# A change to a kernel

A Trainium2 kernel in raw Bass. Each change is traced through the code before it is run; then its result is given, and at the end why.

## The inputs

From the reference program:

~~~python
D_MODEL = 2048
BATCH = 1
SEQ = 256
DEPTH = 1
DEC_BATCH = 8
DEC_SEQ = 8
PAST_LEN = 2048
PAGE_SIZE = 128
MIX_WIDTH = D_MODEL
POOL_WIDTH = MIX_WIDTH // 2
POOL_WINDOWS = (2, 4, 8, 16)
POOL_GROUP = POOL_WIDTH // len(POOL_WINDOWS)
POOL_BUF = max(POOL_WINDOWS) - 1
RWKV_WIDTH = MIX_WIDTH - POOL_WIDTH
HEAD_DIM = 64
N_HEADS = RWKV_WIDTH // HEAD_DIM
DECAY_LORA = 64
AAA_LORA = 64
GATE_LORA = 160
SHIFT_WIDTH = 3 * RWKV_WIDTH + DECAY_LORA + AAA_LORA + GATE_LORA
PROJ_WIDTH = POOL_WIDTH + SHIFT_WIDTH
LNX_EPS = 64e-5
RMS_EPS = 1e-6
N_EXPERTS = 16
N_EXPERT_GROUPS = 4
EXPERTS_PER_GROUP = N_EXPERTS // N_EXPERT_GROUPS
TOP_K = 2
GROUP_SCORE_K = 2
D_EXPERT = D_MODEL // 2
MOE_BLOCK = 128
kernel_name = "hybrid_pool_rwkv7_moe_adaln_step"
~~~

The reference program's inputs, by name, type and shape:

~~~text
x_prompt: float32 [1, 256, 2048]
x_sample: float32 [8, 8, 2048]
state_wkv: float32 [1, 8, 16, 64, 64]
state_pool: float32 [1, 8, 15, 1024]
state_shift: float32 [1, 8, 3360]
c_prompt: float32 [1, 2048]
c_sample: float32 [8, 2048]
w_ada: float32 [1, 2048, 12288]
b_ada: float32 [1, 12288]
norm1_g: float32 [1, 2048]
norm2_g: float32 [1, 2048]
w_in: float32 [1, 2048, 4384]
w_pool: float32 [1, 4, 256, 256]
pool_scale: float32 [1, 1024]
mu_shift: float32 [1, 3360]
w0: float32 [1, 1024]
w2: float32 [1, 64, 1024]
a0: float32 [1, 1024]
a2: float32 [1, 64, 1024]
g2: float32 [1, 160, 1024]
k_k: float32 [1, 1024]
k_a: float32 [1, 1024]
r_k: float32 [1, 1024]
lnx_w: float32 [1, 1024]
lnx_b: float32 [1, 1024]
w_out: float32 [1, 2048, 2048]
w_router: float32 [2048, 16]
b_router: float32 [16]
w_gate: float32 [1, 16, 2048, 1024]
w_up: float32 [1, 16, 2048, 1024]
w_down: float32 [1, 16, 1024, 2048]
final_g: float32 [2048]
~~~

## The kernel

This version passes the check below. Parts that the changes do not touch are left out, as marked.

~~~python
from contextlib import ExitStack
import concourse.bass as bass
from concourse import mybir
from concourse.alu_op_type import AluOpType as ALU
ACT = mybir.ActivationFunctionType
AX = mybir.AxisListType
F32 = mybir.dt.float32
I32 = mybir.dt.int32
U32 = mybir.dt.uint32
P = 128
D = 2048
KT = D // P
NP_TOK, NB, NL = 256, 8, 8
T = NP_TOK + NB * NL
TILES = [(0, 128), (128, 128), (256, 64)]
# ... lines 16 to 24 left out
C = 64
# ... lines 26 to 43 left out
def at(first, n=1):
    return slice(first, first + n) if isinstance(first, int) else bass.ds(first, n)
def earlier(eng, sem, turns, each=1):
    if not isinstance(turns, int) or turns > 0:
        eng.wait_ge(sem, turns * each)
# ... lines 49 to 70 left out
def build(nc, A, O):
    ctx = ExitStack()
    with ctx:
# ... lines 74 to 80 left out
        PS = ctx.enter_context(nc.psum_tensor("PS", [P, 8, 512], F32))
        ident = sb("ident", [P, P])
        eps = sb("eps", [P, 2])
        PT = sb("PT", [P, P])
# ... lines 85 to 113 left out
        past_pe, past_ve, past_pool = (sem(n) for n in "past_pe past_ve past_pool".split())
# ... lines 115 to 122 left out
def phase_a(nc, A, O, sb, sem, sc, G):
    PS, ident, eps, PT, bT, adaT, silT = (G[k] for k in "PS ident eps PT bT adaT silT".split())
    hT, wbuf, abuf, sprevT, spT, onesb, onesd, asum = (G[k] for k in "hT wbuf abuf sprevT spT onesb onesd asum".split())
    w_in, w_ada4, ld_w, ld_wide, wide, wo = (G[k] for k in "w_in w_ada4 ld_w ld_wide wide wo".split())
    part = [v.rearrange("p k n -> p (k n)")[:, 0:UNIT].rearrange("p (k n) -> p k n", k=4)
            for v in (abuf[:, 0], abuf[:, 1], G["catT"])]
    with ExitStack() as es:
        x = sb("x_a", [P, 3, D], scope=sc)
        junk = sb("junk", [P, D], scope=sc)
        crow = sb("crow", [NC9, D], scope=sc)
# ... lines 133 to 141 left out
        ld_c, ld_s, ld_p, ld_b, ld_pool = (sem(n, sc) for n in "ld_c ld_s ld_p ld_b ld_pool".split())
        ld_a = [sem(f"ld_a{j}", sc) for j in range(3)]
        hlo_ok, w1_done = (sem(n, sc) for n in "hlo_ok w1_done".split())
        id_ready, prow_zero, cs_ready = (sem(n, sc) for n in "id_ready prow_zero cs_ready".split())
        t_par, t_c, t_s, t_pool, t_x, x_evac, ada_mm, ada_used = (
            sem(n, sc) for n in "t_par t_c t_s t_pool t_x x_evac ada_mm ada_used".split())
        ada_copied, ada_red, par_ev, c_ev, sq_done, sqrt_done, xs_done, gp_seq, ve_seq, sil_a, x_evac2 = (
            sem(n, sc) for n in "ada_copied ada_red par_ev c_ev sq_done sqrt_done xs_done gp_seq ve_seq sil_a x_evac2".split())
        block = es.enter_context(nc.Block())
        @block.sync
        def _(sp):
# ... lines 153 to 162 left out
            rows = [("mu_shift", 0, 0, 24)] + [(n, 24 + 8 * k, 0, 8) for k, n in enumerate(
# ... lines 164 to 180 left out
        def _(act):
            for i, (t0, n) in enumerate(TILES):
# ... lines 183 to 190 left out
            for i, (t0, n) in enumerate(TILES):
# ... lines 192 to 196 left out
            for i, (t0, n) in enumerate(TILES):
                nc.scalar.activation(ss2[0:n, i:i + 1], ss[0:n, i:i + 1], ACT.Sqrt, bias=eps[0:n, 0:1],
                                     scale=1.0 / D).then_inc(sqrt_done, 1)
            for k in range(0, KT, 2):
                act.wait_ge(t_x, k + 1)
                nc.scalar.copy(hT[:, k, :], PS[:, 4 + k % 4, 0:T]).then_inc(x_evac, 1)
        @block.gpsimd
        def _(pool):
            nc.gpsimd.memset(eps[:, 0:1], RMS_EPS)
            nc.gpsimd.memset(eps[:, 1:2], LNX_EPS).then_inc(gp_seq, 1)
            nc.gpsimd.memset(ident[:, :], 0.0).then_inc(gp_seq, 1)
            pool.wait_ge(gp_seq, 2)
            nc.gpsimd.affine_select(out=ident[:, :], in_=ident[:, :], compare_op=ALU.not_equal, fill=1.0, base=0,
# ... lines 210 to 217 left out
        def _(pe):
            pe.wait_ge(id_ready, 1)
            pe.wait_ge(cs_ready, 1)
            for k in range(KT):
                m = nc.tensor.transpose(PS[:, 0, k * NC9:(k + 1) * NC9], crow[:, k * P:(k + 1) * P],
                                        ident[0:NC9, 0:NC9])
# ... lines 224 to 236 left out
            def turn(i):
                pe.wait_ge(ada_copied, i + 1)
                ada_turn(nc, PS[:, 3, :], asum, ident).then_inc(ada_mm, 1)
# ... lines 240 to 255 left out
            nc.tensor.transpose(PS[:, 1, 0:NROW], prow[0:NROW, :], ident[0:NROW, 0:NROW])
            pe.wait_ge(ld_b, 16)
            nc.tensor.transpose(PS[:, 1, P:P + NADA], brow[:, :], ident[0:NADA, 0:NADA]).then_inc(t_par, 1)
            pe.wait_ge(ld_s, 16)
            for j in range(27):
                n = min(P, SH - j * P)
                m = nc.tensor.transpose(PS[0:n, 2, j * NB:(j + 1) * NB], srow[:, j * P:j * P + n],
                                        ident[0:NB, 0:NB])
            m.then_inc(t_s, 1)
            pe.wait_ge(ld_pool, 16)
            for j in range(8):
                m = nc.tensor.transpose(PS[:, 4 + j // 4, (j % 4) * 120:(j % 4) * 120 + 120],
                                        poolrow[:, j * P:(j + 1) * P], ident[0:120, 0:120])
# ... lines 269 to 275 left out
            for k in range(KT):
                if k >= 4:
                    pe.wait_ge((x_evac, x_evac2)[k % 2], k // 2 - 1)
                for i, (t0, n) in enumerate(TILES):
                    m = nc.tensor.transpose(PS[:, 4 + k % 4, t0:t0 + n], x[0:n, i, k * P:(k + 1) * P],
                                            ident[0:n, 0:n])
# ... lines 282 to 292 left out
        def _(ve):
# ... lines 294 to 305 left out
            def ada_store(i):
# ... lines 307 to 312 left out
                rows = slice(GROUPS[i], GROUPS[i] + 8)
# ... lines 314 to 336 left out
            for i, (t0, n) in enumerate(TILES):
# ... lines 338 to 340 left out
            for i, (t0, n) in enumerate(TILES):
# ... lines 342 to 345 left out
            scales(slice(0, 8))
# ... lines 347 to 353 left out
            modulate(nc, ve, o, hT, gs, adaT[:, SH_A:SH_A + KT, :], done=hlo_ok, ks=(0, 4))
            ada_copy(2)
            ada_store(2)
            scales(slice(8, 16))
# ... lines 358 to 365 left out
def ada_turn(nc, psum, asum, ident):
    for m_ in range(4):
        m = nc.tensor.transpose(psum[:, m_ * P:(m_ + 1) * P], asum[:, m_ * P:(m_ + 1) * P], ident[:, :])
# ... lines 369 to 373 left out
def modulate(nc, ve, o, hT, gs, sh, here=None, done=None, ks=range(0, KT, 4)):
    for k0 in ks:
# ... lines 376 to 394 left out
def phase_b(nc, A, O, sb, sem, sc, G):
    PS, ident, eps, PT, bT, adaT, silT, catT = (G[k] for k in "PS ident eps PT bT adaT silT catT".split())
    hT, wbuf, abuf, sprevT, spT, onesb, onesd, asum = (
        G[k] for k in "hT wbuf abuf sprevT spT onesb onesd asum".split())
    w_in, w_ada, ld_w, ld_wide, wide, wo = (G[k] for k in "w_in w_ada ld_w ld_wide wide wo".split())
# ... lines 400 to 402 left out
    with ExitStack() as es:
        t = lambda name, shape, dt=F32: sb(name, shape, dt, scope=sc)
        s = lambda names: [sem(n, None if n in ("ld_lora", "ld_sraw", "out_w", "out_p") else sc)
                           for n in names.split()]
        EW = EXT + NB * EXTS
        sraw, s0t, sfin, sout = (t(n, [P, NB, C]) for n in "sraw s0t sfin sout".split())
# ... lines 409 to 414 left out
        kk, rn, ka, k2, rk, bv, tb, yw = (t(n, [P, T]) for n in "kk rn ka k2 rk bv tb yw".split())
# ... lines 416 to 428 left out
        sg, aa, gg, cs, cse = (t(n, [P, T]) for n in "sg aa gg cs cse".split())
        cx = ka
        mrow, mcol, mx = (v[:, 0:P].bitcast(I32) for v in (cs, gg, sg))
        lam, ilam, lame = (t(n, [P, T]) for n in "lam ilam lame".split())
# ... lines 433 to 439 left out
        abd, invt, zbd = (t(n, [P, NCH, 2, C]) for n in "abd invt zbd".split())
        inv = t("inv", [P, NCH, C])
        mask_a, gs_, sgy, a4 = (G[n] for n in "mask_a gs_ sgy a4".split())
# ... lines 443 to 450 left out
        (t_s0, s0_ev, l_q, l_a, l_g, lev, z_ev, z_done, pc_ok, t_ss, sq_ok, ss_ev, t_bs, rk_ok, bs_ev, bk_ok,
# ... lines 452 to 454 left out
         sh_ev, out_p, mix_ev, ptok_ev, ext_ok, ext_used, lzs_ok, lora_ok) = s(
            "t_s0 s0_ev l_q l_a l_g lev z_ev z_done pc_ok t_ss sq_ok ss_ev t_bs rk_ok bs_ev bk_ok "
# ... lines 457 to 468 left out
        half = [slice(C * h, C * h + C) for h in range(2)]
        cut = lambda x_: x_.rearrange("p (c t) -> p c t", t=C)
        def mix_out(act, g):
            act.wait_ge(t_pool, g + 1)
            for m_ in range(2):
                m = nc.scalar.activation(catT[:, 2 * g + m_, :], W[2 + m_][:, 0:T], ACT.Copy,
                                         scale=PT[:, R_PS + 2 * g + m_:R_PS + 2 * g + m_ + 1])
            m.then_inc(mix_ev, 1)
        def masks(ve, o):
            ve.wait_ge(k_iota, 6)
            tt, ts = nc.vector.tensor_tensor, nc.vector.tensor_scalar
# ... lines 480 to 483 left out
            o.did(ts(mf[:, :], mx[:, :], float(NL), None, ALU.is_lt))
# ... lines 485 to 488 left out
            for n in range(6):
                o.settle()
                o.did(ts(mf[:, 0:C], mx[:, 0:C], float(2 ** n), None, ALU.is_ge))
                o.did(ts(mg[:, 0:C], mx[:, 0:C], float(2 ** (n + 1)), None, ALU.is_lt))
# ... lines 493 to 498 left out
                o.did(ts(mg[:, 0:C], mask_p[:, 0:C], -1.0, 1.0, ALU.mult, ALU.add))
# ... lines 500 to 502 left out
            o.did(ts(bmask[:, :], bmask_i[:, :], 0.0, None, ALU.is_ge))
            o.did(ts(mg[:, 0:NB], bmask_i[:, :], float(NL), None, ALU.is_lt))
# ... lines 505 to 541 left out
        def _(pool):
            for x_ in (ext, rmask):
                nc.gpsimd.memset(x_ if x_ is ext else x_[:], 1.0 if x_ is rmask else 0.0).then_inc(p_own, 1)
            for g, w in enumerate(WIN):
# ... lines 546 to 564 left out
            for r in half:
                nc.gpsimd.tensor_copy(ident2[r, :], ident[r, r]).then_inc(p_own, 1)
                pool.wait_ge(p_own, 15 + (r is half[1]))
# ... lines 568 to 580 left out
            def pair(i, last):
# ... lines 582 to 586 left out
                for h, r in enumerate(half):
# ... lines 588 to 597 left out
                pool.wait_ge(sq_ok, i + 1)
# ... lines 599 to 635 left out
        def _(pe):
            def project(j, k, i):
# ... lines 638 to 640 left out
                for r in half:
# ... lines 642 to 645 left out
            def mixed(j, k, i):
# ... lines 647 to 651 left out
                for r in half:
# ... lines 653 to 662 left out
            def last_rows(q):
# ... lines 664 to 666 left out
                nc.tensor.transpose(PS[:, 3, (q % 4) * P:(q % 4 + 1) * P], plast[:, q % 2, :], ident[:, :]).then_inc(t_pt, 1)
# ... lines 668 to 717 left out
            def turn(i, ch):
                pe.wait_ge(a_cp, 2 * i + ch + 1)
                ada_turn(nc, PS[:, 3, :], asum, ident).then_inc(a_turn, 1)
            def pair(i, last):
# ... lines 722 to 732 left out
                for q in range(4):
                    m = nc.tensor.transpose(W[0][:, q * P:(q + 1) * P], sraw[:, 2 * q:2 * q + 2, :], ident[:, :])
# ... lines 735 to 742 left out
                pe.wait_ge(sq_ok, i + 1)
# ... lines 744 to 749 left out
                for c in range(NCH):
                    dst = W[1][:, c * P:(c + 1) * P] if c < 4 else W[3][:, P:2 * P]
                    m = nc.tensor.transpose(dst, vp[:, c * C:c * C + P], ident[:, :])
# ... lines 753 to 756 left out
                for c in range(NCH):
                    dst = W[2][:, c * P:(c + 1) * P] if c < 4 else W[3][:, 0:P]
                    m = nc.tensor.transpose(dst, bk[:, c].rearrange("p x t -> p (x t)"), ident[:, :])
# ... lines 760 to 771 left out
                def each(bank, left, right, start, stop):
                    for c in range(NCH):
                        for h, r in enumerate(half):
# ... lines 775 to 797 left out
                for b in range(NB):
                    for h, r in enumerate(half):
# ... lines 800 to 803 left out
                each(2, lambda c, h: mm[:, c, h, 1, :], lambda c, h: uv[:, c, half[h]], True, False)
                pe.wait_ge(sg_ev, i + 1)
                for h, r in enumerate(half):
                    m = nc.tensor.matmul(W[2][r, 4 * C:5 * C], sgy[:, 1, :], ident[:, r], start=False, stop=False,
                                         skip_group_check=True)
                m.then_inc(t_g, 1)
                for h, r in enumerate(half):
                    nc.tensor.matmul(W[3][r, 4 * C:5 * C], ident[:, r], sgy[:, 0, :], start=True, stop=False,
# ... lines 812 to 814 left out
                for c in range(4):
                    now = (0, 4) if c == 0 else (c,)
                    if c:
                        pe.wait_ge(st_ok, 4 * i + c)
                        for h, r in enumerate(half):
# ... lines 820 to 822 left out
                        for h, r in enumerate(half):
# ... lines 824 to 827 left out
                    for x_ in now:
                        for h, r in enumerate(half):
# ... lines 830 to 838 left out
                    for h, r in enumerate(half):
# ... lines 840 to 842 left out
                    for x_ in now:
                        for h, r in enumerate(half):
# ... lines 845 to 853 left out
                for h, r in enumerate(half):
# ... lines 855 to 867 left out
                nc.tensor.transpose(W[2][0:C, 0:P], st[:, :], ident[:, :])
                for q in range(4):
                    m = nc.tensor.transpose(W[1][:, q * P:(q + 1) * P], sfin[:, 2 * q:2 * q + 2, :], ident[:, :])
# ... lines 871 to 880 left out
            for j in range(27):
# ... lines 882 to 885 left out
                m = nc.tensor.transpose(PS[0:NC9, 3 + r // 4, (r % 4) * P:(r % 4) * P + n], zlast[0:n, j, :],
                                        ident[0:n, 0:n])
            m.then_inc(t_sh, 1)
        @block.scalar
        def _(act):
            act.wait_ge(k_zero, 1)
            for q in range(8):
# ... lines 893 to 898 left out
                nc.scalar.copy(ext_prompt(ext), bank[:, 0:NP_TOK])
                nc.scalar.copy(ext_sample(ext, 0, BUF), spT[:, q, :].rearrange("p (b l) -> p b l", l=BUF))
                nc.scalar.copy(ext_sample(ext), bank[:, NP_TOK:T].rearrange("p (b l) -> p b l", l=NL)
# ... lines 902 to 904 left out
                nc.scalar.copy(plast[:, q % 2, :], bank[:, T - P:T]).then_inc(pool_in, 1)
                act.wait_ge(pool_in, q + 1)
                act.sem_inc(pre_ev, 1)
                if q == 5:
                    act.wait_ge(t_pt, 4)
                    nc.scalar.copy(ptok[:, :], PS[:, 3, :]).then_inc(ptok_ev, 1)
# ... lines 911 to 915 left out
            nc.scalar.copy(ptok[:, :], PS[:, 3, :]).then_inc(ptok_ev, 1)
# ... lines 917 to 922 left out
            def pair(i, last):
                earlier(act, zl_ok, i)
                for j in (1, 0, 2):
                    act.wait_ge(wu[j], UBASE[j] + 1 + i)
                    nc.scalar.copy(z3[:, j, 1:1 + NP_TOK], PS[:, j, 0:NP_TOK])
                    nc.scalar.copy(z3[:, j, 1 + NP_TOK:ZW].rearrange("p (b l) -> p b l", l=ZS)[:, :, 1:ZS],
# ... lines 929 to 932 left out
                for b in range(2):
                    for h in range(2):
                        m = nc.scalar.copy(s0[C * h:C * h + C, :, b, :], w0[C * b:C * b + C, :, h, :])
# ... lines 936 to 944 left out
                nc.scalar.copy(gg[:, :], W[3][:, 0:T]).then_inc(lev, 1)
# ... lines 946 to 948 left out
                nc.scalar.activation(rn[:, :], rn[:, :], ACT.Exp, scale=-0.5).then_inc(ss_ev, 1)
                act.wait_ge(cs_ok, i + 1)
                nc.scalar.activation(ilam[:, :], cs[:, :], ACT.Exp, scale=DECAY).then_inc(e_ok, 1)
                nc.scalar.activation(lam[:, :], cs[:, :], ACT.Exp, scale=-DECAY).then_inc(e_ok, 1)
                act.wait_ge(cse_ok, i + 1)
                nc.scalar.activation(lame[:, :], cx[:, :], ACT.Exp, scale=-DECAY).then_inc(e_ok, 1)
                act.wait_ge(t_vt, i + 1)
                for h, r in enumerate(half):
                    v = half[1 - h]
                    nc.scalar.copy(uv[v, 0:4, r], W[1].rearrange("p (c j) -> p c j", j=P)[v, :, r])
                    m = nc.scalar.copy(uv[v, 4, r], W[3][v, P + C * h:P + C * h + C])
# ... lines 960 to 962 left out
                nc.scalar.copy(asum[:, :], PS[:, 3, :]).then_inc(a_cp, 1)
                act.wait_ge(t_tok, i + 1)
                nc.scalar.copy(bkt[:, :, :].rearrange("p c j -> p (c j)"), span(2, 5 * P)).then_inc(tok_ev, 1)
                for n in range(1, LEVELS + 1):
                    act.wait_ge(t_z, 6 * i + n + 1)
                    for h, r in enumerate(half):
                        m = nc.scalar.copy(zbd[r, :, h, :], cut(W[3][r, 0:T]))
                    m.then_inc(z_cp, 1)
                act.wait_ge(t_sg, i + 1)
                nc.scalar.copy(sgy[:, :, :].rearrange("p x t -> p (x t)"), W[3][:, 0:P]).then_inc(sg_ev, 1)
                for c in range(4):
                    now = slice(0, 5, 4) if c == 0 else slice(c, c + 1)
                    act.wait_ge(t_g, 4 * i + c + 1)
                    nc.scalar.copy(gs_[:, now, :], cut(W[2][:, 0:T])[:, now, :]).then_inc(g_ev, 1)
                    act.wait_ge(t_u, 4 * i + c + 1)
                    nc.scalar.copy(uv[half[1], now, half[1]], cut(W[0][:, 0:T])[half[1], now, :]).then_inc(u_ev2, 1)
                    if c == 1:
                        act.wait_ge(a_half, 4 * i + 4)
                        act.wait_ge(a_turn, 2 * i + 1)
                        nc.scalar.copy(asum[:, :], PS[:, 3, :]).then_inc(a_cp, 1)
                act.wait_ge(t_y, i + 1)
                nc.scalar.copy(yw[:, :], W[3][:, 0:T]).then_inc(yt_ev, 1)
# ... lines 985 to 987 left out
                nc.scalar.activation(cse[:, :], cse[:, :], ACT.Exp, scale=-0.5).then_inc(vr_ev, 1)
                act.wait_ge(t_so, i + 1)
                earlier(act, out_w, i, 80)
                nc.scalar.copy(pout[:, :], W[2][0:C, 0:P]).then_inc(so_ev, 1)
                nc.scalar.copy(sout[:, :, :].rearrange("p b j -> p (b j)"), W[1]).then_inc(so_ev, 1)
# ... lines 993 to 999 left out
            nc.scalar.copy(shrow[:, 0:16 * P], PS[0:NC9, 3:7, :].rearrange("p b n -> p (b n)")).then_inc(sh_ev, 1)
            act.wait_ge(t_sh, 2)
            nc.scalar.copy(shrow[:, 16 * P:27 * P], PS[0:NC9, 3:6, :].rearrange("p b n -> p (b n)")[:, 0:11 * P]
                           ).then_inc(sh_ev, 1)
        @block.vector
        def _(ve):
            o = Order(ve, v_own)
            modulate(nc, ve, o, hT, G["gs"], adaT[:, SH_A:SH_A + KT, :], done=h_ok, ks=(8, 12))
# ... lines 1008 to 1031 left out
            for r, (slot, count, b, n, dst) in enumerate(((1, 1, 2, P, lwa), (2, 1, 4, P, lg1), (0, 2, 5, 32, lg2))):
# ... lines 1033 to 1056 left out
            def pair(i, last):
# ... lines 1058 to 1066 left out
                def shifted(j, dst, r=slice(0, P)):
# ... lines 1068 to 1072 left out
                differ(slice(1, 2))
# ... lines 1074 to 1077 left out
                nc.vector.tensor_tensor(tb[:, :], kk[:, :], kk[:, :], ALU.mult).then_inc(sq_ok, 1)
                ve.wait_ge(z_ev, 3 * i + 3)
                differ(slice(0, 3, 2))
                shifted(0, zr[:, :])
                shifted(2, vp[0:C, C:C + T], half[0])
                shifted(2, vp[C:P, 0:T], half[1])
# ... lines 1084 to 1096 left out
                for h, r in enumerate(half):
# ... lines 1098 to 1103 left out
                for h in range(2):
                    r_ = slice(C * h, C * h + C)
# ... lines 1106 to 1117 left out
                for h, r in enumerate(half):
# ... lines 1119 to 1125 left out
                for h, r in enumerate(half):
# ... lines 1127 to 1137 left out
                for n in range(1, LEVELS + 1):
# ... lines 1139 to 1142 left out
                    for h, r in enumerate(half):
# ... lines 1144 to 1158 left out
                for c in range(4):
                    now = slice(0, 5, 4) if c == 0 else slice(c, c + 1)
# ... lines 1161 to 1214 left out
def phase_mix(nc, A, O, sb, sem, G):
    PS, ident, eps, PT, adaT, catT, ring, wo, w_out, s_wo, past_pe, past_pool, ld_w = (
        G[k] for k in "PS ident eps PT adaT catT ring wo w_out s_wo past_pe past_pool ld_w".split())
    x2 = sb("x2", [P, 3, D])
    h2 = sb("h2", [P, 3, D])
    chosen, scores, sel, wts, dest = (sb(n, [P, 3, NE]) for n in "chosen scores sel wts dest".split())
    d01 = sb("d01", [P, 2, 3])
    w01 = sb("w01", [P, 2, 3])
    bei = sb("bei", [1, 64], I32)
    odd, npair = sb("odd", [1, 16]), sb("npair", [1, 2])
    slotf, slotw = sb("slotf", [P, SLOT]), sb("slotw", [P, SLOT])
    pick = sb("pick", [P, 3, SLOT])
    pick2 = sb("pick2", [P, 3, SLOT])
    ss4 = sb("ss4", [P, 3, 4])
    ssq = sb("ssq", [P, 8])
    cat = catT[:, :, :].rearrange("p k t -> p (k t)")
# ... lines 1231 to 1240 stand in the diff
                                "t_sc sc_ev x_ok p2 w_own sq_ok f_own fin_own yg_ok xd_ok xs0_ev xt0_ev").split())
    ld_e = [sem(f"ld_e{j}") for j in range(6)]
    used = [sem(f"used{j}") for j in range(6)]
    w_gate = A["w_gate"][0].rearrange("e (q p k) n -> e q p (k n)", q=4, p=P)
    w_up = A["w_up"][0].rearrange("e (q p k) n -> e q p (k n)", q=4, p=P)
    w_down = A["w_down"][0].rearrange("e (q p k) n -> e q p (k n)", q=4, p=P)
    def load_unit(eng, e, u):
        src = (w_gate, w_up)[u % 2][at(e), u // 2] if u < 8 else w_down[at(e), u - 8]
        eng.dma_start(ring[:, (u % 6) * UNIT:(u % 6 + 1) * UNIT], src.rearrange("e p n -> p (e n)")).then_inc(ld_e[u % 6], 16)
    def unit(u, n):
        return ring[:, (u % 6) * UNIT:(u % 6 + 1) * UNIT].rearrange("p (k n) -> p k n", n=n)
    def gather(pe, b):
        pe.wait_ge(pick_ok, b + 1)
        for c in range(4):
            for i in range(3):
                m = nc.tensor.matmul(PS[C * (c % 2):C * (c % 2) + C, 4 + c // 2, :], pick[:, i, :],
                                     h2[:, i, 512 * c:512 * c + 512], start=(i == 0), stop=(i == 2),
                                     skip_group_check=True)
        m.then_inc(t_pk, 1)
    def picks(ve, b):
# ... lines 1261 to 1263 left out
        ts_.then_inc(p2, 1)
        ve.wait_ge(p2, 2 * b + 1)
# ... lines 1266 to 1270 left out
        nc.vector.tensor_scalar(slotf[:, :], slotf[:, :], float(SLOT), None, ALU.add).then_inc(p2, 1)
        ve.wait_ge(p2, 2 * b + 2)
# ... lines 1273 to 1278 left out
    gtr = mg[:, :, :].rearrange("p k t -> p (k t)")[:, 0:D]
# ... lines 1280 to 1302 left out
    HB, SB = (4, 5, 2, 3, 7, 1, 4, 5), (6, 0)
    BY_ACT = (0, 2, 4, 5, 7)
    with nc.Block() as block:
        @block.sync
        def _(sp):
            for i, (t0, n) in enumerate(TILES):
                src = A["x_prompt"][0, t0:t0 + n] if i < 2 else A["x_sample"].rearrange("b l d -> (b l) d")
                sp.dma_start(x2[0:n, i, :], src).then_inc(s_x, 16)
            sp.dma_start(browt[:, :], A["b_router"].partition_broadcast(P)).then_inc(s_br, 16)
            sp.wait_ge(rz, 1)
# ... lines 1313 to 1324 left out
        def _(pool):
            n_ = [0]
            def own(ins):
                n_[0] += 1
                ins.then_inc(k_own, 1)
                pool.wait_ge(k_own, n_[0])
            own(nc.gpsimd.memset(wrt[:, :, :], 0.0))
            pool.sem_inc(rz, 1)
# ... lines 1333 to 1336 left out
            own(nc.gpsimd.memset(h2[C:P, 2, :], 0.0))
# ... lines 1338 to 1360 left out
        def _(pe):
            def product(g, j):
# ... lines 1363 to 1365 left out
                if isinstance(g, int) and g == 0 and j < 3:
                    for h in range(2):
                        r = slice(64 * h, 64 * h + 64)
# ... lines 1369 to 1374 left out
            def back(g):
                pe.wait_ge(gated, 4 * g + 4)
                pe.wait_ge(x2_ok, g + 1)
                for j in range(4):
                    for i, (t0, n) in enumerate(TILES):
                        m = nc.tensor.transpose(PS[0:n, 4 + i, j * P:(j + 1) * P], gated_tile[:, j, t0:t0 + n],
                                                ident[:, :])
                m.then_inc(t_back, 1)
            for k in range(KT):
                m = nc.tensor.transpose(PS[0:NC9, 4 + k // 4, (k % 4) * P:(k % 4 + 1) * P], adaT[:, GT_M + k, :],
                                        ident[:, :])
            m.then_inc(t_gt, 1)
            for j in range(4):
                product(0, j)
            pe.wait_ge(gt_ev, 1)
            with pe.Fori(1, 4) as g:
                product(g, 0)
                back(g - 1)
                for j in range(1, 4):
                    product(g, j)
            back(3)
            pe.wait_ge(p_own, 2)
            for q in range(8):
                if q >= 5:
# ... lines 1399 to 1413 stand in the diff
                    pe.wait_ge(h_ev, 1)
# ... lines 1415 to 1422 stand in the diff
                m.then_inc(t_h, 1)
            pe.wait_ge(s_rt, 16)
            for k in range(KT):
                if k % 8 == 0:
                    pe.wait_ge(hs_ev, 2 * (k // 8) + 2)
                    pe.wait_ge(h_ev, (2, 5)[k // 8])
                    pe.wait_ge(h_ev2, (2, 3)[k // 8])
                g = k % 4
# ... lines 1431 to 1434 left out
            for i, (t0, n) in enumerate(TILES):
                m = nc.tensor.transpose(PS[0:n, 7, i * P:(i + 1) * P], rlg[:, t0:t0 + n], ident[:, :])
            m.then_inc(t_lg, 1)
            def rows_back(q):
                i, (t0, n), c = q % 3, TILES[q % 3], q // 3
                if q >= 6:
                    pe.wait_ge(hb_ev, q - 5)
                for j in range(4):
                    m = nc.tensor.transpose(PS[0:n, 1 + q % 6, j * P:(j + 1) * P], mg[:, 4 * c + j, t0:t0 + n],
                                            ident[:, :])
# ... lines 1445 to 1460 left out
        def _(act):
            act.wait_ge(t_gt, 1)
            act.wait_ge(p_own, 1)
            nc.scalar.copy(gtr[0:NC9, :], PS[0:NC9, 4:8, :].rearrange("p c n -> p (c n)")).then_inc(gt_ev, 1)
            nc.scalar.activation(ssq[:, 3:4], eps[:, 0:1], ACT.Sqrt)
            for g in range(4):
                act.wait_ge(x2_ok, g + 2)
                for i, (t0, n) in enumerate(TILES):
                    m = nc.scalar.activation(h2[0:n, i, 512 * g:512 * g + 512], x2[0:n, i, 512 * g:512 * g + 512],
                                             ACT.Square, accum_out=ss4[0:n, i, g:g + 1])
                m.then_inc(ss_ok, 1)
            def gates(q):
                act.wait_ge(t_gm, q + 1)
                nc.scalar.copy(gtm[:, q // 4, 512 * (q % 4):512 * (q % 4) + 512], PS[:, GB[q % 5], :]).then_inc(gm_ev, 1)
            for q in (0, 2):
                gates(q)
# ... lines 1477 to 1483 stand in the diff
            for kp in BY_ACT:
                act.wait_ge(t_h, kp + 1)
                for k in (2 * kp, 2 * kp + 1):
                    m = nc.scalar.activation(mg[:, k, 0:NP_TOK], PS[:, HB[kp], k % 2 * NP_TOK:(k % 2 + 1) * NP_TOK],
                                             ACT.Identity, scale=gs2[:, k, 0:1], bias=adaT[:, SH_M + k, 0:1])
                m.then_inc(h_ev, 1)
            nc.scalar.activation(ssq[:, 7:8], eps[:, 0:1], ACT.Sigmoid)
            act.wait_ge(t_rt, 1)
            nc.scalar.copy(rlg, PS[:, 6, 0:T]).then_inc(rt_ev, 1)
            act.wait_ge(lg_ok, 1)
            for i, (t0, n) in enumerate(TILES):
                m = nc.scalar.activation(scores[0:n, i, :], logit[0:n, i, :], ACT.Sigmoid)
            m.then_inc(sc_ok, 1)
            for q in range(12):
                i, (t0, n), c = q % 3, TILES[q % 3], q // 3
                act.wait_ge(t_hb, q + 1)
                nc.scalar.copy(h2[0:n, i, 512 * c:512 * c + 512], PS[0:n, 1 + q % 6, :]).then_inc(hb_ev, 1)
        @block.vector
        def _(ve):
            o = Order(ve, o_own)
            tt, ts = nc.vector.tensor_tensor, nc.vector.tensor_scalar
# ... lines 1505 to 1518 left out
            def add(g):
                ve.wait_ge(t_back, g + 1)
                for i, (t0, n) in enumerate(TILES):
                    xs = x2[0:n, i, at(g * 512, 512)]
                    m = nc.vector.tensor_tensor(xs, xs, PS[0:n, 4 + i, :], ALU.add)
# ... lines 1524 to 1531 left out
            step(ts(gs2[:, :, :], adaT[:, SC_M:SC_M + KT, :], 1.0, None, ALU.add))
            step(tt(gs2[:, :, :], gs2[:, :, :], PT[:, R_G2:R_G2 + KT].unsqueeze(2).broadcast_to([P, KT, NC9]), ALU.mult))
            ve.sem_inc(gs_ok, 1)
            def gates(q):
                ve.wait_ge(t_gm, q + 1)
                nc.vector.tensor_copy(gtm[:, q // 4, 512 * (q % 4):512 * (q % 4) + 512], PS[:, GB[q % 5], :]
                                      ).then_inc(gm_ev2, 1)
            def turned(kp):
                ve.wait_ge(t_h, kp + 1)
                for k in (2 * kp, 2 * kp + 1):
                    m = nc.vector.tensor_scalar(mg[:, k, 0:NP_TOK], PS[:, HB[kp], k % 2 * NP_TOK:(k % 2 + 1) * NP_TOK],
# ... lines 1543 to 1549 stand in the diff
                tt(each, PS[:, SB[half], :].rearrange("p (k b l) -> p k b l", b=NB, l=NL), spread(gs2[:, ks, 1:NC9]),
                   ALU.mult).then_inc(hs_ev, 1)
                ve.wait_ge(hs_ev, 2 * half + 1)
                tt(each, each, spread(adaT[:, SH_M + 8 * half:SH_M + 8 * half + 8, 1:NC9]), ALU.add).then_inc(hs_ev, 1)
            for q in (1, 3):
                gates(q)
            ve.wait_ge(p_own, 1)
            ve.wait_ge(ss_ok, 4)
            nc.vector.tensor_reduce(ssq[:, 0:3], ss4[:, :, :], AX.X, ALU.add).then_inc(sd_ok, 1)
# ... lines 1559 to 1574 stand in the diff
                    logit[0:n, i0:i1, :], PS[0:n, 7, i0 * P:i1 * P].rearrange("p (i g e) -> p i e g", g=4, e=32)
                    [:, :, 0:NE, :], AX.X, ALU.add)
            m.then_inc(lg_ok, 1)
            ve.wait_ge(sc_ok, 1)
            ve.wait_ge(s_br, 16)
            step(tt(sel[:, :, :], scores[:, :, :], browt[:, :].unsqueeze(1).broadcast_to([P, 3, NE]), ALU.add))
            s4 = sel[:, :, :].rearrange("p i (g e) -> p (i g) e", e=EPG)
            rival = s4.unsqueeze(2).broadcast_to([P, 12, EPG, EPG])
            mine = s4.unsqueeze(3).broadcast_to([P, 12, EPG, EPG])
            for n, (a, b, op) in enumerate(((0, 1, ALU.max), (0, 1, ALU.min), (2, 3, ALU.max), (2, 3, ALU.min))):
# ... lines 1585 to 1619 left out
            step(ts(small[:, 2, :], small[:, 2, :], 1e-37, None, ALU.max))
# ... lines 1621 to 1629 left out
            step(ts(nb[:, 2, :], nb[:, 2, :], float(SLOT), None, ALU.mult))
# ... lines 1631 to 1641 left out
            o.did(ts(d01[:, 0, :], d01[:, 0, :], big, None, ALU.add))
            o.did(ts(d01[:, 1, :], d01[:, 1, :], -1.0, None, ALU.add))
# ... lines 1644 to 1656 left out
            o.did(ts(npair[:, 0:1], npair[:, 1:2], 2.0, None, ALU.mult))
            o.did(ts(bef[:, :], bef[:, :], float(NE - 1), None, ALU.min))
# ... lines 1659 to 1665 left out
    with ExitStack() as es:
        t = lambda name, shape: sb(name, shape, scope=es)
        xs = t("xs", [P, 2, 512])
# ... lines 1669 to 1674 left out
        ysb = t("ysb", [P, 4, 512])
        tmp = t("tmp", [P, 2, 512])
        fg = h2[:, 0, :]
        block = es.enter_context(nc.Block())
        blocks = lambda eng: eng.value_load(bei[0:1, 32:33], min_val=NE, max_val=MAXB + 1)
        pairs = lambda eng: eng.value_load(bei[0:1, 33:34], min_val=NE // 2, max_val=(MAXB + 1) // 2)
        side = [slice(C * h, C * h + C) for h in range(2)]
        back = [(i, t0, n, c) for i, (t0, n) in enumerate(TILES) for c in range(4)]
# ... lines 1683 to 1688 stand in the diff
            n = blocks(sp)
            for u in range(6, 12):
                sp.wait_ge(used[u % 6], 1)
                load_unit(sp, 0, u)
            with sp.Fori(1, n) as b:
                e = sp.value_load(bei[0:1, bass.ds(b, 1)], min_val=0, max_val=NE - 1)
                for u in range(12):
                    sp.wait_ge(used[u % 6], 2 * b + u // 6)
# ... lines 1697 to 1699 left out
            sp.wait_ge(s_fin, 1)
            sp.dma_start(O["y_sample"].rearrange("b l d -> (b l) d"), x2[0:C, 2, :]).then_inc(y_out, 16)
            sp.wait_ge(s_fin, 2)
            sp.dma_start(O["y_prompt"][0, 0:P], x2[:, 0, :]).then_inc(y_out, 16)
            for h in range(2):
                sp.wait_ge(s_fin, 3 + h)
                sp.dma_start(O["y_prompt"][0, P:2 * P, h * D // 2:(h + 1) * D // 2],
                             x2[:, 1, h * D // 2:(h + 1) * D // 2]).then_inc(y_out, 16)
            sp.wait_ge(y_out, 64)
        @block.tensor
        def _(pe):
            n = pairs(pe)
            def gather_turn(b):
                pe.wait_ge(xs_ev, b + 1)
                for q in range(2):
                    for m_ in range(4):
                        m = nc.tensor.transpose(PS[:, 6 + q, m_ * P:(m_ + 1) * P], xs[:, q, m_:512:4], ident[:, :])
                m.then_inc(t_xt, 1)
            def send_back(j, r):
                i, t0, n_, c = back[r]
                if r == 0:
                    pe.wait_ge(dn_ev, j * 2)
                    pe.wait_ge(pw_ev, j * 2)
                pe.wait_ge(sc_ev, NBK * j + r + 1)
                nc.tensor.matmul(PS[0:n_, 2 + r % 2, :], pwt[:, t0:t0 + n_], ysb[:, c, :], start=True,
                                 stop=True).then_inc(t_sc, 1)
            def experts(j, h):
# ... lines 1727 to 1729 left out
                for q in range(4):
                    for u in (2 * q, 2 * q + 1):
                        pe.wait_ge(ld_e[u % 6], 32 * b + 16 * (u // 6) + 16)
                    for k in range(4):
                        for c in range(2):
                            for g in range(2):
# ... lines 1736 to 1739 left out
                                if k == 3 and c == 1:
                                    m.then_inc(used[(2 * q + g) % 6], 1)
                        if 1 <= 4 * q + k <= NBK and h == 0 and not isinstance(j, int):
                            send_back(j, 4 * q + k - 1)
                if h == 1:
                    pe.wait_ge(dn_ev, b)
# ... lines 1746 to 1748 left out
                for f in range(FT):
                    m = nc.tensor.transpose(PS[:, 3, f * SLOT:(f + 1) * SLOT],
                                            sgt[:, 256 * (f // 2) + f % 2:256 * (f // 2) + 256:2], ident[0:SLOT, 0:SLOT])
# ... lines 1752 to 1754 left out
                pe.wait_ge(sc_ev, NBK * j + NBK + 2)
                pe.sem_inc(past_pe, 1)
                for i in range(3):
                    m = nc.tensor.matmul(PS[side[h], 2, i * P:(i + 1) * P], pw[:, 0, i, :], ident[:, :],
# ... lines 1759 to 1762 left out
                for q in range(4):
                    u = 8 + q
                    pe.wait_ge(ld_e[u % 6], 32 * b + 32)
                    for k in range(2):
                        for c in range(4):
                            m = nc.tensor.matmul(PS[C * (c % 2):C * (c % 2) + C, 4 + c // 2, :], att[:, 2 * q + k, :],
                                                 unit(u, D)[:, k, 512 * c:512 * c + 512],
                                                 start=(q == 0 and k == 0), stop=(q == 3 and k == 1),
                                                 skip_group_check=True)
                    m.then_inc(used[u % 6], 1)
            pe.sem_inc(t_sc, NBK)
            pe.wait_ge(xs0_ev, 1)
            gather_turn(0)
            pe.wait_ge(xt0_ev, 1)
# ... lines 1777 to 1781 left out
            pe.wait_ge(dn_ev, n * 2)
            pe.wait_ge(pw_ev, n * 2)
            pe.wait_ge(xt_ev, n * 2 + 1)
            for r, (i, t0, n_, c) in enumerate(last):
                if r == 4:
                    pe.wait_ge(yg_ok, 3)
                if 6 <= r < 10:
                    pe.wait_ge(sc_ev, n * NBK + r - 3)
                elif r >= 10:
                    pe.wait_ge(xd_ok, r - 9)
                nc.tensor.matmul(PS[0:n_, LB[r % 6], :], pwt[:, t0:t0 + n_], (ysb if i == 2 else ysg)[:, c, :], start=True,
                                 stop=True).then_inc(t_sc, 1)
        @block.scalar
        def _(act):
            n = pairs(act)
            def gather_out(b):
                act.wait_ge(t_pk, b + 1)
                nc.scalar.copy(xs[:, 0, :], PS[:, 4, :])
                nc.scalar.copy(xs[:, 1, :], PS[:, 5, :]).then_inc(xs_ev, 1)
            def experts(j, h):
                b = j * 2 + h
                act.wait_ge(used[7 % 6], 2 * b + 2)
                earlier(act, t_at, b)
                nc.scalar.activation(sgt[:, :], PS[0:C, 0:2, :].rearrange("p c n -> p (c n)"), ACT.Sigmoid
                                     ).then_inc(up_ev, 1)
                nc.scalar.copy(ups[:, :], PS[C:P, 0:2, :].rearrange("p c n -> p (c n)")).then_inc(up_ev, 1)
                gather_out(b + 1)
                act.wait_ge(t_at, b + 1)
                nc.scalar.copy(att[:, :, :].rearrange("p f s -> p (f s)"), PS[:, 3, :]).then_inc(at_ev, 1)
                act.wait_ge(t_pw, b + 1)
                act.wait_ge(t_sc, NBK * j + NBK)
                nc.scalar.copy(pwt[side[h], :], PS[side[h], 2, 0:T]).then_inc(pw_ev, 1)
                act.wait_ge(used[11 % 6], 2 * b + 2)
                for c in range(2):
                    m = nc.scalar.copy(ysb[side[h], c::2, :], PS[side[c], 4:6, :])
                m.then_inc(dn_ev, 1)
            act.wait_ge(t_pk, 1)
            nc.scalar.copy(xs[:, 0, :], PS[:, 4, :]).then_inc(xs_ev, 1)
            act.wait_ge(t_xt, 1)
            nc.scalar.copy(xt[:, 8:16, :].rearrange("p (h m) s -> p m h s", h=2),
                           PS[:, 7, :].rearrange("p (m h s) -> p m h s", m=4, h=2)).then_inc(xt0_ev, 1)
            experts(0, 0)
            experts(0, 1)
            with act.Fori(1, n) as j:
                experts(j, 0)
                experts(j, 1)
            nc.scalar.activation(ssq[:, 7:8], eps[:, 0:1], ACT.Sqrt)
            for r, (i, t0, n_, c) in enumerate(last):
                if i == 2:
                    act.wait_ge(x_ok, n * NBK + r + 3)
                else:
                    act.wait_ge(xd_ok, r - 3)
                nc.scalar.activation(h2[0:n_, 1, 512 * c:512 * c + 512], x2[0:n_, i, 512 * c:512 * c + 512], ACT.Square,
                                     accum_out=ss4[0:n_, i, c:c + 1]).then_inc(sq_ok, 1)
                if c == 3:
                    act.wait_ge(f_own, r // 4 + 1)
                    nc.scalar.activation(ssq[0:n_, 4 + i:5 + i], ssq[0:n_, i:i + 1], ACT.Sqrt, bias=eps[0:n_, 0:1],
                                         scale=1.0 / D).then_inc(a_own, 1)
        @block.vector
        def _(ve):
# ... lines 1842 to 1848 left out
            def gated(b, r):
                i, t0, n_, c = back[r]
                ve.wait_ge(t_sc, NBK * b + r + 1)
                ve.wait_ge(x_ok, NBK * b + r + 1)
                nc.vector.tensor_tensor(tmp[0:n_, r % 2, :], PS[0:n_, 2 + r % 2, :],
                                        gtm[0:n_, i // 2, 512 * c:512 * c + 512], ALU.mult).then_inc(sc_ev, 1)
            def experts(j, h):
                b = j * 2 + h
                picks(ve, b + 1)
                if h == 0 and not isinstance(j, int):
                    for r in range(NBK):
# ... lines 1860 to 1868 left out
            ve.sem_inc(sc_ev, 2 + NBK)
            ve.wait_ge(t_pk, 1)
            nc.vector.tensor_copy(xs[:, 1, :], PS[:, 5, :]).then_inc(xs0_ev, 1)
# ... lines 1872 to 1879 left out
            o = Order(ve, f_own)
            def squares(at_, i):
                n_ = TILES[i][1]
                ve.wait_ge(sq_ok, 4 * at_ + 4)
                o.did(nc.vector.tensor_reduce(ssq[0:n_, i:i + 1], ss4[0:n_, i, :], AX.X, ALU.add))
            def inverse(at_, i):
                n_ = TILES[i][1]
                ve.wait_ge(a_own, at_ + 1)
                nc.vector.reciprocal(ssq[0:n_, 4 + i:5 + i], ssq[0:n_, 4 + i:5 + i]).then_inc(fin_own, 1)
                ve.wait_ge(fin_own, at_ + 1)
            def finish(i, lo, hi):
                n_ = TILES[i][1]
                xx = x2[0:n_, i, lo:hi]
                nc.vector.scalar_tensor_tensor(out=xx, in0=xx, scalar=ssq[0:n_, 4 + i:5 + i], in1=fg[0:n_, lo:hi],
                                               op0=ALU.mult, op1=ALU.mult).then_inc(s_fin, 1)
# ... lines 1895 to 1909 stand in the diff
                    nc.vector.tensor_tensor(xx, xx, PS[0:n_, LB[r % 6], :], ALU.add).then_inc(xd_ok, 1)
                if r == 8:
                    squares(0, 2)
                if r == 9:
                    inverse(0, 2)
                    ve.wait_ge(s_fg, 16)
                    finish(2, 0, D)
                    squares(1, 0)
            inverse(1, 0)
            finish(0, 0, D)
            squares(2, 1)
            inverse(2, 1)
            for h in range(2):
                finish(1, h * D // 2, (h + 1) * D // 2)
        @block.gpsimd
        def _(pool):
            n = pairs(pool)
            pool.sem_inc(x_ok, 2 + NBK)
            def weights(b):
# ... lines 1929 to 1934 left out
                m.then_inc(w_own, 1)
                pool.wait_ge(w_own, 2 * b + 1)
# ... lines 1937 to 1939 left out
                nc.gpsimd.tensor_scalar(slotw[:, :], slotw[:, :], float(SLOT), None, ALU.add).then_inc(w_own, 1)
                pool.wait_ge(w_own, 2 * b + 2)
            def add(b, r):
                i, t0, n_, c = back[r]
                pool.wait_ge(sc_ev, NBK * b + r + 3)
                xx = x2[0:n_, i, 512 * c:512 * c + 512]
                nc.gpsimd.tensor_tensor(xx, xx, tmp[0:n_, r % 2, :], ALU.add).then_inc(x_ok, 1)
            weights(0)
            weights(1)
            with pool.Fori(1, n) as j:
                for r in range(NBK):
                    add(j, r)
                weights(j * 2)
                weights(j * 2 + 1)
            for r in range(4):
# ... lines 1955 to 1961 stand in the diff
OUTPUTS = [("y_prompt", (1, NP_TOK, D)), ("y_sample", (NB, NL, D)), ("wkv_p", (1, 1, RW // HD, HD, HD)),
           ("pool_p", (1, 1, BUF, PW)), ("shift_p", (1, 1, SH)), ("wkv_s", (1, NB, RW // HD, HD, HD)),
           ("pool_s", (1, NB, BUF, PW)), ("shift_s", (1, NB, SH))]
def kernel(**inputs):
    import numpy as np
    import concourse.bacc as bacc
    from concourse.bass_utils import run_bass_kernel_spmd
    nc = bacc.Bacc("TRN2", target_bir_lowering=False, num_devices=1)
# ... lines 1970 to 1975 left out
~~~

## The check

Each version is built for the chip and then run in the instruction-level simulator with its race detector on. The run must end, and the outputs must be finite and agree with the reference within bounds. A version can fail by a data race, a semaphore race, a deadlock, NaN or inf, wrong values, a read of memory that it has not written, or a refusal by the build. The simulator fills memory that was never written with NaN and refuses most reads of bytes that still belong to an earlier tile.

## Change 1, to the kernel above

~~~diff
--- before.py
+++ after.py
@@ -1231,10 +1231,10 @@
     gtm = cat[:, 0:2 * D].rearrange("p (v n) -> p v n", v=2)
     (s_x, s_br, s_rt, o_own, p_own, t_mix, u_wo, gated, t_back, x2_ok, ss_ok, sd_ok, xn_ok, t_h, h_ev, hm_ok, t_rt,
      rt_ev, t_lg, lg_ok, sc_ok, t_hb, hb_ev, ch_ok, t_pos, be_ok, k_own, a_own, s_fg, s_fin, y_out, t_gt, gt_ev,
-     t_gm, gm_ev, gm_ev2, rz, gs_ok, h_ev2, hs_ev) = (
+     t_gm, gm_ev, gm_ev2, rz, gs_ok, xn_ok2, t_hs, h_ev2, hs_ev) = (
         sem("m_" + n) for n in ("s_x s_br s_rt o_own p_own t_mix u_wo gated t_back x2_ok ss_ok sd_ok xn_ok t_h h_ev "
                                 "hm_ok t_rt rt_ev t_lg lg_ok sc_ok t_hb hb_ev ch_ok t_pos be_ok k_own a_own s_fg "
-                                "s_fin y_out t_gt gt_ev t_gm gm_ev gm_ev2 rz gs_ok h_ev2 hs_ev").split())
+                                "s_fin y_out t_gt gt_ev t_gm gm_ev gm_ev2 rz gs_ok xn_ok2 t_hs h_ev2 hs_ev").split())
     (pick_ok, t_pk, xs_ev, t_xt, xt_ev, act_ev, up_ev, gu_ok, t_at, at_ev, dn_ev, pw_ok, t_pw, pw_ev, t_sc, sc_ev,
      x_ok, p2, w_own, sq_ok, f_own, fin_own, yg_ok, xd_ok, xs0_ev, xt0_ev) = (
         sem("e_" + n) for n in ("pick_ok t_pk xs_ev t_xt xt_ev act_ev up_ev gu_ok t_at at_ev dn_ev pw_ok t_pw pw_ev "
@@ -1399,15 +1399,23 @@
                     pe.wait_ge((gm_ev, gm_ev2)[(q - 5) % 2], (q - 5) // 2 + 1)
                 nc.tensor.matmul(PS[:, GB[q % 5], :], hot[:, q // 4, :], gtr[:, 512 * (q % 4):512 * (q % 4) + 512],
                                  start=True, stop=True).then_inc(t_gm, 1)
-            pe.wait_ge(xn_ok, 3)
             for kp in range(8):
+                if kp % 4 == 0:
+                    pe.wait_ge(xn_ok2, 2 * (kp // 4) + 2)
+                if kp == 4:
+                    pe.wait_ge(gm_ev, 4)
+                if kp % 4 == 0:
+                    for k in range(2 * kp, 2 * kp + 8):
+                        m = nc.tensor.transpose(PS[:, SB[k // 8], k % 8 * C:k % 8 * C + C], h2[0:C, 2, k * P:(k + 1) * P],
+                                                ident[0:C, 0:C])
+                    m.then_inc(t_hs, 1)
+                    pe.wait_ge(xn_ok, kp // 4 + 1)
                 if kp == 2:
                     pe.wait_ge(gm_ev2, 2)
                 elif kp == 3:
                     pe.wait_ge(gm_ev, 3)
                 elif kp == 4:
                     pe.wait_ge(gm_ev2, 3)
-                    pe.wait_ge(gm_ev, 4)
                 elif kp == 5:
                     pe.wait_ge(gm_ev2, 4)
                 elif kp == 6:
@@ -1415,8 +1423,6 @@
                 elif kp == 7:
                     pe.wait_ge(h_ev2, 1)
                 for k in (2 * kp, 2 * kp + 1):
-                    nc.tensor.transpose(PS[:, SB[k // 8], k % 8 * C:k % 8 * C + C], h2[0:C, 2, k * P:(k + 1) * P],
-                                        ident[0:C, 0:C])
                     for i in range(2):
                         m = nc.tensor.transpose(PS[:, HB[kp], k % 2 * NP_TOK + i * P:k % 2 * NP_TOK + (i + 1) * P],
                                                 h2[:, i, k * P:(k + 1) * P], ident[:, :])
@@ -1477,7 +1483,9 @@
             act.wait_ge(sd_ok, 1)
             nc.scalar.activation(ssq[:, 4:7], ssq[:, 0:3], ACT.Sqrt, bias=eps[:, 0:1], scale=1.0 / D).then_inc(ss_ok, 1)
             act.wait_ge(sd_ok, 2)
-            nc.scalar.activation(h2[:, 1, :], x2[:, 1, :], ACT.Copy, scale=ssq[:, 5:6]).then_inc(xn_ok, 1)
+            for h in range(2):
+                nc.scalar.activation(h2[:, 1, h * D // 2:(h + 1) * D // 2], x2[:, 1, h * D // 2:(h + 1) * D // 2],
+                                     ACT.Copy, scale=ssq[:, 5:6]).then_inc(xn_ok, 1)
             for q in (4, 6):
                 gates(q)
             act.wait_ge(gs_ok, 1)
@@ -1543,7 +1551,7 @@
                                                 gs2[:, k, 0:1], adaT[:, SH_M + k, 0:1], ALU.mult, ALU.add)
                 m.then_inc(h_ev2, 1)
             def samples(half):
-                ve.wait_ge(t_h, 4 * half + 4)
+                ve.wait_ge(t_hs, half + 1)
                 ks = slice(8 * half, 8 * half + 8)
                 each = mg[:, ks, NP_TOK:T].rearrange("p k (b l) -> p k b l", l=NL)
                 spread = lambda v: v.unsqueeze(3).broadcast_to([P, 8, NB, NL])
@@ -1559,16 +1567,17 @@
             ve.wait_ge(ss_ok, 5)
             nc.vector.reciprocal(ssq[:, 4:7], ssq[:, 4:7]).then_inc(sd_ok, 1)
             ve.wait_ge(sd_ok, 2)
-            for i in (0, 2):
-                n = TILES[i][1]
-                ts(h2[0:n, i, :], x2[0:n, i, :], ssq[0:n, 4 + i:5 + i], None, ALU.mult).then_inc(xn_ok, 1)
+            for h in range(2):
+                for i in (2, 0):
+                    n, ks = TILES[i][1], slice(h * D // 2, (h + 1) * D // 2)
+                    ts(h2[0:n, i, ks], x2[0:n, i, ks], ssq[0:n, 4 + i:5 + i], None, ALU.mult).then_inc(xn_ok2, 1)
             for q in (5, 7):
                 gates(q)
+            samples(0)
             turned(1)
             turned(3)
-            samples(0)
+            samples(1)
             turned(6)
-            samples(1)
             ve.wait_ge(t_lg, 1)
             for i0, i1, n in ((0, 2, P), (2, 3, C)):
                 m = nc.vector.tensor_reduce(
@@ -1683,6 +1692,7 @@
         NBK = len(back)
         last = [(i, *TILES[i], c) for i in (2, 0, 1) for c in range(4)]
         LB = (2, 3, 0, 1, 6, 7)
+        temps = (tmp[:, 0, :], tmp[:, 1, :], xs[:, 0, :], xs[:, 1, :])
         ysg = ring[:, 0:D].rearrange("p (c n) -> p c n", c=4)
         @block.sync
         def _(sp):
@@ -1895,15 +1905,15 @@
             prompt = gtm[:, 0, :].rearrange("p (c n) -> p c n", c=4)
             ve.wait_ge(used[0], n * 4)
             nc.vector.tensor_tensor(ysg[side[0], :, :], ysb[side[0], :, :], prompt[side[0], :, :], ALU.mult).then_inc(yg_ok, 1)
-            ve.wait_ge(dn_ev, n * 2)
-            for c in range(2):
+            ve.wait_ge(used[5], n * 4)
+            ve.wait_ge(x_ok, n * NBK + 2)
+            for c in (1, 0):
                 nc.vector.tensor_tensor(ysg[side[1], c::2, :], PS[side[c], 4:6, :], prompt[side[c], c::2, :], ALU.mult
                                         ).then_inc(yg_ok, 1)
             for r, (i, t0, n_, c) in enumerate(last):
                 ve.wait_ge(t_sc, n * NBK + r + 1)
                 if i == 2:
-                    ve.wait_ge(x_ok, n * NBK + r + 1)
-                    nc.vector.tensor_tensor(tmp[0:n_, r % 2, :], PS[0:n_, LB[r % 6], :], gtm[0:n_, 1, 512 * c:512 * c + 512],
+                    nc.vector.tensor_tensor(temps[r][0:n_, :], PS[0:n_, LB[r % 6], :], gtm[0:n_, 1, 512 * c:512 * c + 512],
                                             ALU.mult).then_inc(sc_ev, 1)
                 else:
                     xx = x2[0:n_, i, 512 * c:512 * c + 512]
@@ -1955,7 +1965,7 @@
                 c = last[r][3]
                 pool.wait_ge(sc_ev, n * NBK + r + 3)
                 xx = x2[0:C, 2, 512 * c:512 * c + 512]
-                nc.gpsimd.tensor_tensor(xx, xx, tmp[0:C, r % 2, :], ALU.add).then_inc(x_ok, 1)
+                nc.gpsimd.tensor_tensor(xx, xx, temps[r][0:C, :], ALU.add).then_inc(x_ok, 1)
 INPUTS = ["x_prompt", "x_sample", "state_wkv", "state_pool", "state_shift", "c_prompt", "c_sample", "w_ada", "b_ada",
           "norm1_g", "norm2_g", "w_in", "w_pool", "pool_scale", "mu_shift", "w0", "w2", "a0", "a2", "g2", "k_k", "k_a",
           "r_k", "lnx_w", "lnx_b", "w_out", "w_router", "b_router", "w_gate", "w_up", "w_down", "final_g"]
~~~

### Trace

1. The diff, hunk by hunk.
 - Semaphores `xn_ok2` and `t_hs` are added to both name lists in the same position.
 - PE: sample transposes move from two per `kp` to eight at `kp` 0 (bank `SB[0]`=6) and eight at `kp` 4 (bank `SB[1]`=0). They signal `t_hs`, with waits on `xn_ok2`, `xn_ok` and an earlier `gm_ev` 4.
 - ScalarE: `h2[:, 1, :]` is scaled in two halves of 1024, each incrementing `xn_ok`.
 - VectorE: `samples` waits on `t_hs`. Rows 2 and 0 of `h2` are scaled in halves, each incrementing `xn_ok2`. The evacuation order becomes samples(0), turned(1), turned(3), samples(1), turned(6).
 - `temps` names four [P, 512] views: both of `tmp` and both of `xs`.
 - VectorE tail: `ve.wait_ge(dn_ev, n * 2)` becomes waits on `used[5]` and `x_ok`; the loop runs `c in (1, 0)`; the per-r `x_ok` wait goes; `temps[r]` replaces `tmp`.
 - GpSimd tail reads `temps[r]`.

2. Normalisation counts. VectorE emits (2,h0), (0,h0), (2,h1), (0,h1), so `xn_ok2` runs 1 to 4. At `kp` 0 PE waits for 2, then reads `h2[0:C, 2, k*P...]` for k 0..7, which is columns 0..1023, exactly h0. The prompt transposes need row 0 h0 (same wait) and row 1 h0 (`xn_ok` >= 1). At `kp` 4 the thresholds are 4 and 2, covering k 8..15. `kp` 3 reads k 6 and 7, still in h0. Each semaphore has one incrementing engine. The counts are right.

3. Could the new order deadlock? PE issues gate matmuls q 0..7 first; q=5, 6, 7 wait `gm_ev` 1, `gm_ev2` 1, `gm_ev` 2, from gates 0, 1, 2, all ahead of the scaling. VectorE then scales, runs gates(5) and gates(7), and waits `t_hs` 1, which PE gives after `xn_ok2` 2. turned(1) and turned(3) need `t_h` 2 and 4. PE at `kp` 4 needs `gm_ev` 4, from ScalarE `gates(6)`, which follows only its two scalings. `kp` 7 needs `h_ev2` 1, from turned(1), earlier than samples(1). turned(6) needs `t_h` 7, which PE reaches with `h_ev` 1. No cycle exists.

4. Router waits after the reorder: `hs_ev` 2 is samples(0), and `h_ev2` 2 is turned(1) and turned(3), with `h_ev` 2 covering kp 0 and 2. For k=8, `hs_ev` 4, `h_ev2` 3 and `h_ev` 5 cover the rest. `rlg` is read from bank 6, which samples(0) has left by `hs_ev` 2.

5. Does samples(0) overwrite `gtr`, an alias of the first 2048 columns of `mg`, too early? The readers are gate matmuls q 0..7, issued before the transposes that signal `t_hs`. The Trainium skill's TensorE page says matmuls start and complete in program order, so `t_hs` 1 closes it.

6. Bank 0 at `kp` 4 waits `gm_ev` 4 but not yet `gm_ev2` 3. The definition of `GB` is left out. The old waits place q3 in bank 2, q4 in 3 and q7 in 1, leaving q5 and q6 for banks 7 and 0. With q6 in bank 0 the moved wait fits; the opposite assignment cannot be shown from the printed lines. Bank 6 last held the third tile of `back(3)`, read by `add(3)`, and the square sums behind `xn_ok2` depend on `x2_ok` from that add.

7. `temps` at the tail. `last` starts with i=2 for r 0..3, so indexing stays within four. `x_ok` starts at 2+NBK and gains NBK in each of n-1 loop trips, reaching n*NBK+2: exactly the new wait, so every older GpSimd read of `tmp` has ended and no deadlock arises. Is `xs` still read by PE at r=2? Every `gather_turn` precedes the final matmuls in PE order, and VectorE waits `t_sc` n*NBK+3 before writing `xs[:, 0]`, so the transposes have completed. GpSimd waits `sc_ev` n*NBK+r+3; from base n*NBK+2 that is the r-th write. All operands are SBUF, legal for GpSimd.

8. The replaced `dn_ev` wait. `used[5]` rises at u=5 and u=11 in each of 2n experts, so 4n means the last down projection has completed: banks 4 and 5 hold final data. But ScalarE reads the same banks. For the last b=2n-1, `act.wait_ge(used[11 % 6], 2 * b + 2)` is also `used[5]` >= 4n, followed by `nc.scalar.copy(ysb[side[h], c::2, :], PS[side[c], 4:6, :])` for c=0 then 1, and only then `dn_ev`. Both engines are released by the same increment. Formerly `dn_ev` n*2 put VectorE after both ScalarE copies.

9. Does the order `(1, 0)` keep them apart? ScalarE begins on partitions 0..63 and VectorE on 64..127, so the first two reads use different quadrants. Then ScalarE moves to c=1, on 64..127. No semaphore makes it wait for VectorE's first multiply, and none makes VectorE's c=0 read wait for ScalarE's first copy. `x_ok` orders GpSimd, and `yg_ok` goes to PE. By the engine rates, 1024 columns cost ScalarE about (172+1024)/1.2 = 997 ns and VectorE at 1x about (120+1024)/0.96 = 1192 ns. ScalarE can therefore enter the upper quadrants of banks 4 and 5 while VectorE's instruction on them is open. The two may be in different banks at that moment, 4 against 5, but this is timing and not an ordering.

10. Is a read beside a read harmless? The Trainium skill's PSUM page says ScalarE and VectorE reading one bank and quadrant together raise the collision error and mostly return wrong data, and that such accesses need semaphores by bank and quadrant. The bytes themselves have no writer here, so only a bank-conflict check would object.

11. Weighing. The normalisation split, `t_hs` and `temps` all close. The fault most likely to be met is the unordered ScalarE and VectorE reads of PSUM banks 4 and 5 after the shared `used[5]` release. Whether a read-read overlap is reported is the remaining doubt. The forecast is a PSUM bank conflict, with passing a real possibility.

Verdict before the run: it fails with a data race (chance of passing: 45 in 100).

### Result

The version failed with a data race.

~~~text
PsumBankConflict: PSUM bank conflict (core 0): DVE READ(PS) and the earlier Activation READ(PS) both use PSUM bank 4, partitions 64-95, and nothing orders them: the earlier instruction is Activation instruction #638 and engine DVE is only synchronized with Activation instructions through #635.
Prior Instruction I-5839 : ACT TensorCopy out=[dt.float32@ysb_set+131584:[[2048, 64], [1024, 2], [1, 512]]] in=[dt.float32@PS_set+264192:[[4096, 64], [1, 1024]]]  update:S[e_dn_ev]++1
Current Instruction I-6084 : DVE TensorTensor wait:S[e_x_ok]>=R[DVE_tmp_6081] out=[dt.float32@ring_set+1573376:[[24576, 64], [1024, 2], [1, 512]]] in=[dt.float32@PS_set+264192:[[4096, 64], [1, 1024]], dt.float32@catT_set+328192:[[5120, 64], [1024, 2], [1, 512]]] op=AluOpType.mult  update:S[e_yg_ok]++1
~~~

## Trying a fix

Steps 8 and 9 found it. Partition 64, column 2048 places both reads at c=1, bank 4: Activation #638 updating `e_dn_ev`, and the loop's first DVE multiply updating `e_yg_ok`. `used[5]` releases both engines; the repair must put DVE after `dn_ev` `n * 2`, which also orders c=0.

~~~diff
--- before.py
+++ after.py
@@ -1906,5 +1906,5 @@
             ve.wait_ge(used[0], n * 4)
             nc.vector.tensor_tensor(ysg[side[0], :, :], ysb[side[0], :, :], prompt[side[0], :, :], ALU.mult).then_inc(yg_ok, 1)
-            ve.wait_ge(used[5], n * 4)
+            ve.wait_ge(dn_ev, n * 2)
             ve.wait_ge(x_ok, n * NBK + 2)
             for c in (1, 0):
~~~

`dn_ev` gains one per expert on the second ScalarE copy, so `n * 2` follows both copies, which themselves waited for `used[5]`. The `x_ok` wait, the `(1, 0)` loop and `temps` stay. PE already waits for the same count, so no new cycle appears. The remaining risk is a later fault hidden by this stop, such as the reuse of `xs`; step 7 orders that through `t_sc`. Chance of passing: 90 in 100.

The patched version passed the check.

The run confirms that the `dn_ev` wait removes the bank conflict in the check and that no later fault followed, the forecast's reuse of `xs` included; the patched version was not run on a chip. The patch cures the fault. It gives up the start of VectorE's two multiplies before ScalarE's copies end, which the `used[5]` wait allowed, and the `(1, 0)` order now has no bearing on the conflict. The `dn_ev` wait before both multiplies is one order that serves, not the only one that a repair could make: a separate signal after each ScalarE copy, with VectorE's loop in the order `(0, 1)` and a wait for the matching signal before each multiply, would order the reads too. The other hunks were not tested alone.

## Why change 1 failed

The Trainium skill's PSUM page gives the deciding rule: two engines on one bank and quadrant need ordering, reads included. Before the change, `dn_ev` at `n * 2`, signalled by the later copy, protected these lines. On a chip an overlap raises `PSUM_COLLISION` and mostly returns wrong data. Whether these two overlap in a given run depends on timing (not run).

The trace in hindsight. Steps 8 and 9 decided it, and step 10 holds: a bank-conflict check is what objected.

Step 3 is false in "follows only its two scalings": `gates(4)` also precedes `gates(6)` on ScalarE; no cycle results.

Step 6 rested on `GB`, which is left out, and partly on left-out `x2_ok` lines. The patched version keeps the moved waits and passes, which settles the bank 0 doubt for the check. The doubt in step 11 over whether a read-read overlap is reported is settled: unordered reads are reported.

To carry over. When a wait on another engine's evacuation is replaced by a wait on the producer, check whether that engine may still be accessing the same PSUM bank and quadrant, with nothing left that orders the two engines. Two reads by different engines need an order there too, and opposite loop orders do not give one.
